# A change to a kernel

A Trainium2 kernel in raw Bass. Each change is traced through the code before it is run; then its result is given, and at the end why.

## The inputs

From the reference program:

~~~python
D_MODEL = 1024
BATCH = 1
SEQ = 1024
DEPTH = 1
DEC_BATCH = 8
DEC_SEQ = 16
PAST_LEN = 512
CHUNK = 64
Q_BLOCK = 128
N_HEADS = 8
QK_NOPE = 64
QK_ROPE = 32
V_HEAD = 64
Q_LORA = 256
KV_LORA = 128
ROPE_THETA = 10000.0
MLA_SCALE = (QK_NOPE + QK_ROPE) ** -0.5
CONV_WIDTH = 512
CONV_K = 3
MIX_WIDTH = N_HEADS * V_HEAD + CONV_WIDTH
IN_WIDTH = Q_LORA + KV_LORA + QK_ROPE + 3 * CONV_WIDTH
SPLITS = [Q_LORA, Q_LORA + KV_LORA, Q_LORA + KV_LORA + QK_ROPE,
          Q_LORA + KV_LORA + QK_ROPE + CONV_WIDTH, Q_LORA + KV_LORA + QK_ROPE + 2 * CONV_WIDTH]
N_MEM = 256
X_HEADS = 4
X_HEAD_DIM = D_MODEL // X_HEADS
X_SCALE = X_HEAD_DIM ** -0.5
N_GROUPS = 4
EXPERTS_PER_GROUP = 8
N_EXPERTS = N_GROUPS * EXPERTS_PER_GROUP
TOP_K = 2
D_EXPERT = 512
MOE_BLOCK = 128
ALPHA = (2 * DEPTH) ** 0.25
BETA = (8 * DEPTH) ** -0.25
LN_EPS = 1e-5
RMS_EPS = 1e-6
kernel_name = "hybrid_mla_shortconv_hiermoe_stream_step"
~~~

The reference program's inputs, by name, type and shape:

~~~text
x_prompt: float32 [1, 1024, 1024]
x_sample: float32 [8, 16, 1024]
cache_kv_latent: float32 [1, 8, 512, 128]
cache_k_rope: float32 [1, 8, 512, 32]
cache_conv: float32 [1, 8, 2, 512]
cache_mem_k: float32 [1, 8, 256, 4, 256]
cache_mem_v: float32 [1, 8, 256, 4, 256]
mem_prompt: float32 [1, 256, 1024]
w_in: float32 [1, 1024, 1952]
q_norm_g: float32 [1, 256]
kv_norm_g: float32 [1, 128]
w_uq: float32 [1, 256, 768]
w_ukv: float32 [1, 128, 1024]
conv_w: float32 [1, 3, 512]
w_out: float32 [1, 1024, 1024]
ln1_g: float32 [1, 1024]
ln1_b: float32 [1, 1024]
w_xq: float32 [1, 1024, 1024]
w_xk: float32 [1, 1024, 1024]
w_xv: float32 [1, 1024, 1024]
w_xo: float32 [1, 1024, 1024]
ln2_g: float32 [1, 1024]
ln2_b: float32 [1, 1024]
w_router_group: float32 [1, 1024, 4]
b_router_group: float32 [1, 4]
w_router_expert: float32 [1, 1024, 32]
b_router_expert: float32 [1, 4, 8]
w_exp_gate: float32 [1, 32, 1024, 512]
w_exp_up: float32 [1, 32, 1024, 512]
w_exp_down: float32 [1, 32, 512, 1024]
ln3_g: float32 [1, 1024]
ln3_b: float32 [1, 1024]
~~~

## The kernel

This version passes the check below. Parts that the changes do not touch are left out, as marked.

~~~python
import concourse.bass as bass
from concourse import mybir
from contextlib import ExitStack, contextmanager
def consts_table():
    import numpy as np
    p = np.arange(128)
    ident = np.eye(128, dtype=np.float32)
    tri = (p[:, None] < p[None, :]).astype(np.float32)
    ones = np.ones((128, 128), np.float32)
    half = 16
    inv = (np.float32(10000.0) ** (-np.arange(half, dtype=np.float32) / np.float32(half))).astype(np.float32)
    rope = np.zeros((128, 9, 64), np.float32)
# ... lines 13 to 18 left out
    slot = 2 * (128 * np.arange(9)[None, :, None] + p[:, None, None]) + np.arange(2)[None, None, :] + 1
    return np.ascontiguousarray(np.concatenate(
        [ident, tri, ones, rope.reshape(128, -1), iota, slot.reshape(128, -1).astype(np.float32)], 1), np.float32)
class Count:
    def __init__(self, name):
        self.name, self.fixed, self.local, self.turn = name, 0, 0, None
    def next(self, by=1):
        self.local += by
        return by
    def value(self):
        own = self.fixed + self.local
        return own if self.turn is None else own + self.turn[0] * self.turn[1]
# ... lines 31 to 36 left out
def encoder_layer_kernel(nc, A, O):
# ... lines 38 to 40 left out
    P, D, NT, PT = 128, 1024, 9, 8
    NB, ROWS, PAST = 8, 16, 512
    H, DN, DR, DV = 8, 64, 32, 64
    HW = DN + DR
    QL, KL, CW = 256, 128, 512
    INW = QL + KL + DR + 3 * CW
    XH, XD, MEM = 4, 256, 256
    NG, EG, NE, FE = 4, 8, 32, 512
    KT = D // P
# ... lines 50 to 73 left out
    def by_rows(name):
        return A[name].rearrange("l (k p) n -> p (l k) n", p=P)
    w_in_rows = by_rows("w_in")
# ... lines 77 to 79 left out
    memkT_dram = nc.dram_tensor("memory_keys_turned", [P, KT * MEM], f32).ap()
# ... lines 81 to 89 left out
    with ctx:
        def sb(name, shape, dt=f32):
            return ctx.enter_context(nc.sbuf_tensor(name, shape, dt))[tuple(slice(None) for _ in shape)]
# ... lines 93 to 99 left out
        with nc.sbuf_tensor("x_high0", [P, D], f32r) as first:
            x_high = [first[:, :]]
# ... lines 102 to 109 left out
        with nc.sbuf_tensor("x_high1", [P, D], f32r) as second:
            x_high.append(second[:, :])
# ... lines 112 to 127 left out
        ARENA, ROUNDED = 47872, 30720
        with nc.sbuf_tensor("arena", [P, ARENA], f32) as whole:
            arena = whole[:, :]
        with nc.sbuf_tensor("below", [P, 24576], f32) as lower:
            below = lower[:, :]
        LOWS, LAST_LOW = 39168 + 2 * D, 7 * 2 * INW + INW
        x_low = []
# ... lines 135 to 140 stand in the diff
        beside = sb("beside", [P, ARENA - ROUNDED])
        mixTs = beside[:, 46336 - ROUNDED:46336 - ROUNDED + 4 * P].rearrange("p (k c) -> p k c", k=4)
        def area(at, *dims):
            n = 1
            for d in dims:
                n *= d
            assert at + n <= ARENA, (at, dims)
            got, names = arena[:, at:at + n], "abc"[:len(dims)]
            if len(dims) == 1:
                return got
            return got.rearrange(f"p ({' '.join(names)}) -> p {' '.join(names)}",
                                 **{c: d for c, d in zip(names, dims)})
        def pair(at, *dims):
# ... lines 154 to 156 left out
            return [area(at + u * n, *dims) for u in (0, 1)]
        def aside(at, *dims):
# ... lines 159 to 161 left out
            got, names = beside[:, at - ROUNDED:at - ROUNDED + n], "abc"[:len(dims)]
# ... lines 163 to 165 left out
        memkT = area(KEEP + 2304, KT, MEM)
        memv = area(KEEP + 4352, 2, D)
        ATT = KEEP + 6400
        attn = area(KEEP + 2304, PT, H * DV)
        w_ukv = aside(31232, H, DN + DV)
        latT = aside(32256, NT * P)
        krTs = aside(33408, P)
# ... lines 173 to 181 stand in the diff
            return rounded[:, c * 2 * D + D:(c + 1) * 2 * D]
        w_in_high = [rounded[:, k * 2 * INW:k * 2 * INW + INW] for k in range(KT)]
        w_in_low = [rounded[:, k * 2 * INW + INW:(k + 1) * 2 * INW] for k in range(KT - 1)] + [w_in_last]
        w_in_raw = [(beside[:, at - ROUNDED:at - ROUNDED + INW], slot) for at, slot in ((43648, 0), (45600, 1), (32000, 2))]
        assert LOWS == WORK + 2 * D
        w_uq, x_a, qrow, cqT = area(33536, 2, H * HW), pair(35072, D), pair(37120, H * HW), pair(38656, 2, P)
        krT, gbs, us = aside(WORK, D), pair(40192, CW), pair(46720, CW)
        q_gain, kv_gain = area(43264, QL), area(43264 + QL, KL)
        rot_q = [(area(o, H, DR), area(o + H * DR, H, DR)) for o in (43648, 44160)]
        cqn, ckvn, krpad, sq_junk = pair(44672, QL), pair(45184, KL), pair(45440, HW), area(45632, QL)
        rot_k = [(area(o, 1, DR), area(o + DR, 1, DR)) for o in (45888, 45952)]
        qh, q_first = pair(WA + 16384, PT, HW), area(LOWS + D, PT, HW)
        pr, prT = pair(WORK + 4096, D), pair(WORK + 6144, PT, P)
        kT_hi, kT_lo, qT_hi, qT_lo = ([rounded[:, at + u * D:at + (u + 1) * D] for u in (0, 1)] for at in (0, 2 * D, 4 * D, 6 * D))
        SEEN = HW + PT
        latT_hi, latT_lo = (rounded[:, at:at + PT * P] for at in (KEEP, KEEP + D))
        wv_hi, wv_lo = (rounded[:, at:at + H * DV] for at in (KEEP + 2304, KEEP + 2304 + H * DV))
        wk_hi, wk_lo = (x_low[0][:, at:at + H * DN] for at in (0, H * DN))
        kr_all = area(WA + 16384, DN + NB * 4 * DR)
        lat_all, lat_new = area(WA + 18048, NB, 4 * KL), area(WA + 22144, NB, KL)
        q_s, pT_b = area(WA + 23168, H, HW), pair(WA + 23168, 5, P)
        wukT, ctxT = aside(VAL, H, P), aside(VAL + 2048, H, P)
        qabs, qTs = aside(VAL + 1024, NB, H, ROWS), aside(VAL + 3072, NB, H, ROWS)
        latTb, krTb, p_b = [aside(32256 + u * PAST, PAST) for u in (0, 1)], [aside(41216 + u * PAST, PAST) for u in (0, 1)], [area(at, PAST + ROWS) for at in (WA + 17472, 42240)]
        w_out_raw = [below[:, 8192 + k * D:8192 + (k + 1) * D] for k in range(KT)]
        ring = [below[:, at:at + D] for at in (16384, 17408, 18432, 19456)]
        ring += [beside[:, at - ROUNDED:at - ROUNDED + D] for at in (41216, 42240)]
        wq_raw = [(ring[k % 6], *((0, 112) if k < 6 else (k - 5, 32))) for k in range(KT)]
        wo_raw = [(ring[k % 4], *((3, 80) if k < 4 else (k - 4, (128, 48, 48, 96)[k - 4]))) for k in range(KT)]
        rows_hi, rows_lo = ([rounded[:, 20480 + u * 2048 + half * D:20480 + u * 2048 + half * D + D] for u in (0, 1)] for half in (0, 1))
        x1T = rounded[:, 20480:24576].rearrange("p (u s k c) -> p s k u c", u=2, s=2, k=KT)
        gain1, shift1 = area(KEEP, D), area(KEEP + D, D)
        xr, res = pair(VAL, D), pair(VAL + 2048, D)
        cv0, cv1 = area(VAL + 8192, 4, CW), area(39168, 4, CW)
        conv_rows = [area(at, CW) for at in (46848, 47360, 45312, 45824)]
        gain2 = area(46336, D)
        xa = [pair(43264, D)] + [pair(KEEP, D)] * 3
        oT = beside[:, ATT - ROUNDED:ATT - ROUNDED + NT * D].rearrange("p (t k c) -> p t k c", t=NT, k=KT)
        qxT_p, probs, probsT = area(40192, KT, 2 * P), pair(42240, D), area(44288, KT, 2 * P)
        q_sample, qxT_s = area(40192, D), conv_w[:, 0:2, :].rearrange("p a c -> p (a c)").rearrange("p (k c) -> p k c", k=KT)
        xr2, res2 = pair(KEEP, D), pair(26624, D)
        qx_b, px_b, pxT_b = area(28928, KT, 32), area(29184, MEM), area(29440, 2, P)
        x2T, po_b = area(29696, KT, P), area(28928 - 256, MEM)
        mk_b, mv_b, mkT_b = area(40192, 2, D), area(42240, 2, D), area(44288, KT, MEM)
        CH = 12
        w_raw = [beside[:, o:o + 4 * D] for o in (0, 8448, 12544)]
        gate_raw, up_raw = ([w_raw[g][:, at:at + 4 * FE] for g in (0, 1)] for at in (0, 4 * FE))
# ... lines 229 to 231 left out
        def as_both(part):
            return part.rearrange("p (s n) -> p s n", s=2)
        def halves(at, n):
            return [[rounded[:, at + (2 * u + s) * n:at + (2 * u + s + 1) * n] for s in (0, 1)] for u in (0, 1)]
        xT_parts, hidT_parts = halves(CH * 2 * D, D), halves(CH * 2 * D + 4 * D, FE)
        xg, yo = ([beside[:, at + u * D:at + (u + 1) * D] for u in (0, 1)] for at in (4 * D, 6 * D))
        hid = [conv_w[:, u, :] for u in (0, 1)]
        MORE = 2 * NT
        at = [36864]
        def route(*dims):
# ... lines 242 to 244 left out
            got, names = beside[:, at[0] - ROUNDED:at[0] - ROUNDED + size], "abc"[:len(dims)]
            at[0] += size
# ... lines 247 to 253 left out
        assert at[0] <= 39168
        at[0] = 47360
# ... lines 256 to 259 left out
        assert at[0] <= ARENA
        r_cmp, r_cmp2 = r_prod.rearrange("p k t e -> p (k t e)")[:, 0:NE * NT].rearrange("p (e t) -> p e t", t=NT), \
            r_prod.rearrange("p k t e -> p (k t) e")
        sel_slot = rounded[:, 26624:26624 + 2 * PT * P].rearrange("p (k t c) -> p k t c", k=2, t=PT)
        sel_blk = rounded[:, 28672:28672 + 2 * NT * NE].rearrange("p (k t e) -> p k t e", k=2, t=NT)
        sel_last = rounded[:, 29248:29248 + 2 * P].rearrange("p (k t c) -> p k t c", k=2, t=1)
        more_slot, more_blk = rounded[:, 26624:26624 + MORE * P].rearrange("p (n c) -> p n c", n=MORE), \
            rounded[:, 29248:29248 + 2 * MORE].rearrange("p (n c) -> p n c", c=2)
        xl = [area(WA + t * D, D) for t in range(NT)]
        gain3, shift3 = area(WA + 9 * D, D), area(WA + 10 * D, D)
        yk = [area(WA + (11 + 2 * t) * D, 2, D) for t in range(NT)]
# ... lines 271 to 274 left out
        T = [ctx.enter_context(nc.psum_tensor(f"T{u}", [P, 1024], f32)) for u in (0, 1)]
        M = [ctx.enter_context(nc.psum_tensor(f"M{u}", [P, 1024], f32)) for u in (0, 1)]
        gate_ps = [M[0][:, 0:512], T[1][:, 512:1024]]
        consts_in, mem_in = sem("consts_in"), sem("mem_in")
        win_lo_in, win_hi_in = sem("win_lo_in"), sem("win_hi_in")
        mem_ps, mem_act, mem_dve, mem_out = sem("mem_ps"), sem("mem_act"), sem("mem_dve"), sem("mem_out")
# ... lines 281 to 283 left out
        x_in = [sem(f"x_in{u}") for u in (0, 1)]
        xT_ps, xT_ready = sem("xT_ps"), sem("xT_ready")
        latent_ps, conv_ps = sem("latent_ps"), sem("conv_ps")
        sumsq_ready, rrms_ready, gates_ready = (sem(n) for n in ("sumsq_ready", "rrms_ready", "gates_ready"))
        w_high, w_low, xT_low = (sem(n) for n in ("w_high", "w_low", "xT_low"))
# ... lines 289 to 306 left out
        ring_in = [sem(f"ring_in{r}") for r in range(4)]
# ... lines 308 to 321 left out
        raw_in = [sem(f"raw_in{g}") for g in range(3)]
# ... lines 323 to 328 left out
        last_in = [sem(f"last_in{t}") for t in range(NT)]
# ... lines 330 to 333 left out
        def two(j):
            return [(2 * j, 0, j), (2 * j + 1, 1, j)]
# ... lines 336 to 340 left out
        def in_turn(tiles, first, second):
            for n, tile in enumerate(tiles):
# ... lines 343 to 347 left out
        def _(sp):
            for u in (0, 1):
                sp.sem_inc(gb_out[u], 16)
                sp.sem_inc(lat_out[u], 32)
                sp.sem_inc(u_out[u], 16)
# ... lines 353 to 364 stand in the diff
            for u in (0, 1):
                sp.dma_start(x_a[u], x_p[u * P:(u + 1) * P, :]).then_inc(x_in[u], 16)
            load_w_in(2)
            for dst, src in ((q_gain, A["q_norm_g"]), (kv_gain, A["kv_norm_g"]), (b_router[:, 0:NG], A["b_router_group"]),
                             (b_router[:, NG:], A["b_router_expert"].rearrange("l g e -> l (g e)"))):
# ... lines 370 to 391 stand in the diff
            sp.dma_start(us_dram[:, 0:2, :], cache_conv).then_inc(edge_out, 16)
            def store_rows(tiles):
                for t, u, n in tiles:
                    sp.wait_ge(gates_ready, t + 1)
# ... lines 396 to 411 left out
            with sp.Fori(0, 3) as j:
                for t, u, n in two(j):
                    sp.wait_ge(xT_ps, t + 1)
                    sp.dma_start(x_a[u], x_p[ds((t + 2) * P, P), :]).then_inc(x_in[u], 16)
                store_rows(two(j))
            sp.wait_ge(xT_ps, 7)
            sp.dma_start(x_a[0], x_s).then_inc(x_in[0], 16)
            store_rows(two(3))
# ... lines 420 to 440 left out
            w_out_rows, w_xq_rows, w_xo_rows = by_rows("w_out"), by_rows("w_xq"), by_rows("w_xo")
# ... lines 442 to 462 left out
            def load_x(t):
                if t > 1:
                    sp.wait_ge(norm_out[t % 2], 16 * (t // 2))
                sp.dma_start(xr[t % 2], tokens(x_p, x_s, t)).then_inc(x_in[t % 2], 16)
# ... lines 467 to 469 left out
            def load_xa(t, into):
                sp.wait_ge(norm_out[t % 2], 16 * (t // 2 + 1))
                sp.dma_start(into[t % 2], x1_dram[t * P:(t + 1) * P, :]).then_inc(x_in[t % 2], 16)
# ... lines 473 to 480 left out
            for k in range(6):
                sp.dma_start(wq_raw[k][0], w_xq_rows[:, k, :]).then_inc(ring_in[wq_raw[k][1]], 16)
            for t in range(PT - 1):
# ... lines 484 to 487 left out
                if t == PT - 3:
                    sp.wait_ge(conv_ready, PT)
                    for first in (0, 1):
                        sp.wait_ge(norm_out[first], 16)
# ... lines 492 to 498 stand in the diff
                sp.wait_ge(w_low, 2 * KT + k - 5)
                sp.dma_start(wq_raw[k][0], w_xq_rows[:, k, :]).then_inc(ring_in[wq_raw[k][1]], 16)
            store_x1(PT - 1)
            sp.wait_ge(rows_low, NT)
# ... lines 503 to 506 left out
            sp.wait_ge(w_low, 3 * KT)
            for k in range(4):
                sp.dma_start(wo_raw[k][0], w_xo_rows[:, k, :]).then_inc(ring_in[wo_raw[k][1]], 16)
# ... lines 510 to 512 left out
            for k in range(4, KT):
                sp.wait_ge(w_low, 3 * KT + k - 3)
                sp.dma_start(wo_raw[k][0], w_xo_rows[:, k, :]).then_inc(ring_in[wo_raw[k][1]], 16)
            def load_x1(t):
# ... lines 517 to 519 left out
                sp.dma_start(xr2[t % 2], x1_dram[t * P:(t + 1) * P, :]).then_inc(x_in[t % 2], 16)
# ... lines 521 to 543 left out
            def load_half(e, g):
                for src, raw in ((w_gate, gate_raw), (w_up, up_raw)):
                    sp.dma_start(raw[g], src[ds(e, 1), :, 4 * g:4 * g + 4, :].rearrange("e p k n -> p (e k n)")).then_inc(raw_in[g], 16)
# ... lines 547 to 553 left out
            def load_down(e):
                sp.dma_start(w_raw[2], w_down[ds(e, 1), :, :, :].rearrange("e p k n -> p (e k n)")).then_inc(raw_in[2], 16)
# ... lines 556 to 579 left out
            sp.wait_ge(ye_out[1], 16 * (NE // 2))
            sp.wait_ge(ye_out[0], 16 * more + 16 * (NE // 2))
            for t in range(NT):
                sp.dma_start(yk[t], ye_pairs[t * P:(t + 1) * P, :, :]).then_inc(last_in[t], 16)
            for n, t in enumerate(SEQ):
# ... lines 585 to 591 stand in the diff
            sp.wait_ge(norm_out[0], 16 * 10)
            sp.wait_ge(norm_out[1], 16 * 8)
        @block.tensor
        def _(pe):
            pe.sem_inc(ctx_ps, 2)
            def transposes(out, rows, n, width=P):
                for k in range(n):
                    got = nc.tensor.transpose(out[:, k * P:(k + 1) * P] if width == P else out[0:width, k * P:(k + 1) * P],
                                              rows[:, k * width:(k + 1) * width], ident)
                return got
            def product(out, lhsT, w, cols, halves=(0, 1)):
                for half, (c0, c1) in zip(halves, cols):
                    for k in range(KT):
                        w_k = w[k] if isinstance(w, list) else w[:, k, :]
                        got = nc.tensor.matmul(out[:, half * 512:half * 512 + c1 - c0], lhsT[:, k, :], w_k[:, c0:c1],
                                               start=(k == 0), stop=(k == KT - 1))
                return got
            BOTH = [(0, 512), (512, 1024)]
# ... lines 610 to 655 stand in the diff
                            for k in range(KT):
                                for part in parts:
                                    got = nc.tensor.matmul(T[u][:, c:c + CW], x[:, k * P:(k + 1) * P], part[k][:, GC + c:GC + c + CW],
                                                           start=(k == 0 and part is w_in_high and x is x_high[u]),
                                                           stop=(k == KT - 1 and x is x_low[u]))
# ... lines 661 to 673 left out
            with pe.Fori(0, PT // 2 - 1) as j:
                project(two(j))
                turn_x(two(j + 1))
            project(two(PT // 2 - 1))
            turn_x(LAST_TILE)
# ... lines 679 to 682 left out
            for c, dst in enumerate((T[0], T[1], M[0], M[1])):
                for i in (0, 1):
                    tile = slice((2 * c + i) * P, (2 * c + i + 1) * P)
# ... lines 686 to 695 left out
            def keys(h, c):
                out, head, rows = T[1][0:DN, 512:], slice(h * DN, (h + 1) * DN), slice(c * 512, (c + 1) * 512)
# ... lines 698 to 700 left out
            def scores(g):
# ... lines 702 to 710 left out
                q = slice(i * P, (i + 1) * P)
                for c in range(0, (i + 1) * P, 512):
                    c1 = min(c + 512, (i + 1) * P)
                    nc.tensor.matmul(T[n % 2][:, c:c1], qT_hi[u][0:SEEN, q], kT_hi[u][0:SEEN, c:c1], start=True, stop=False)
                    nc.tensor.matmul(T[n % 2][:, c:c1], qT_hi[u][0:HW, q], kT_lo[u][0:HW, c:c1], start=False, stop=False)
                    got = nc.tensor.matmul(T[n % 2][:, c:c1], qT_lo[u][0:HW, q], kT_hi[u][0:HW, c:c1], start=False, stop=True)
# ... lines 717 to 776 left out
            def turn_cache(b):
# ... lines 778 to 781 left out
                for c in range(4):
                    at = (4 * b + c) * DR
                    got = nc.tensor.transpose(T[1][0:HW, 512 + c * P:512 + (c + 1) * P], kr_all[:, at:at + HW], ident)
                got.then_inc(latb_ps, 1)
            def cache_scores(b):
                u, new = b % 2, slice(b * ROWS, (b + 1) * ROWS)
# ... lines 788 to 829 left out
            def three_products(out, hi, lo, k):
                for x, parts in ((hi, (high, low)), (lo, (high,))):
                    for c in (0, 512):
                        for part in parts:
                            got = nc.tensor.matmul(out[:, c:c + 512], x[k], part(k)[:, c:c + 512],
                                                   start=(k == 0 and x is hi and part is high), stop=(k == KT - 1 and x is lo))
                return got
            def chunks(rows):
# ... lines 838 to 849 left out
            def turn_x1(t, rows):
# ... lines 851 to 853 left out
                else:
                    pe.wait_ge(x_in[u], 16 * (2 * (5 - u) + t // 2))
                transposes(T[u if t > 1 else 1 - u], rows, KT).then_inc(rowsT_ps, 1)
            turn_mix(0)
            for t in range(NT):
# ... lines 859 to 863 left out
                if t == 0:
                    pe.wait_ge(w_low, 2 * KT)
                if t > 1:
                    pe.wait_ge(sum_done, t - 1)
                for k in range(KT):
                    got = three_products(M[u], chunks(rows_hi[u]), chunks(rows_lo[u]), k)
# ... lines 870 to 875 left out
            def first_queries(out):
                pe.wait_ge(rows_high, NT + 2)
                pe.wait_ge(rows_low, NT + 1)
                for k in range(KT):
                    pe.wait_ge(w_low, 2 * KT + k + 1)
# ... lines 881 to 901 left out
            def cross_scores(j):
# ... lines 903 to 905 left out
                for u in (0, 1):
# ... lines 907 to 910 left out
                    for h in range(XH):
                        for c in (0, 1):
                            got = nc.tensor.matmul(M[u][:, h * MEM:(h + 1) * MEM], qxT_p[:, 2 * h + c, u * P:(u + 1) * P], memkT[:, 2 * h + c, :],
# ... lines 914 to 971 left out
            def memory_scores(b):
# ... lines 973 to 975 left out
                for h in range(XH):
                    for c in (0, 1):
                        got = nc.tensor.matmul(T[1][h * 32:(h + 1) * 32, 0:MEM], qx_b[:, 2 * h + c, :], mkT_b[:, 2 * h + c, :],
# ... lines 979 to 998 left out
            def outward(t, ks):
                u = t % 2
                for k in ks:
# ... lines 1002 to 1008 left out
                    if t == 0:
                        pe.wait_ge(w_low, 3 * KT + k + 1)
                    got = three_products(M[u], chunks(rows_hi[u]), chunks(rows_lo[u]), k)
# ... lines 1012 to 1053 left out
            hi, lo = chunks(rows_hi[0]), chunks(rows_lo[0])
            for c in (0, 512):
                for k in range(KT):
                    for x, part in ((hi, high), (hi, low), (lo, high)):
                        got = nc.tensor.matmul(M[0][:, c:c + 512], x[k], part(k)[:, c:c + 512], start=(k == 0 and x is hi and part is high),
                                               stop=(k == KT - 1 and x is lo))
# ... lines 1060 to 1095 left out
            def split_product(out, x, w, c, first, last):
                for n, (xs, ws) in enumerate(((0, 0), (0, 1), (1, 0))):
# ... lines 1098 to 1192 left out
                    gate_up(b, 0, range(2, KT))
                    turn_hidden(b, 0)
                    down(b, 0)
            for _ in range(40):
# ... lines 1197 to 1203 stand in the diff
                for k in (0, 1):
                    for c in (0, 512):
                        got = nc.tensor.matmul(out[:, c:c + 512], diag[2 * n + k], yk[t][:, k, c:c + 512], start=(k == 0), stop=(k == 1))
                got.then_inc(picks_ps, 1)
        @block.scalar
# ... lines 1209 to 1236 stand in the diff
                    nc.scalar.activation(cqn[u], M[u][:, 0:QL], ACT.Square, scale=float(QL) ** -0.5, accum_out=sumsq[u][:, 0:1])
                    nc.scalar.activation(sq_junk[:, u * KL:(u + 1) * KL], M[u][:, QL:QL + KL], ACT.Square, scale=float(KL) ** -0.5,
                                         accum_out=sumsq[u][:, 1:2]).then_inc(sumsq_ready, 1)
                    act.wait_ge(gb_out[u], 16 * n + 16)
# ... lines 1241 to 1265 left out
            with act.Fori(0, PT // 2 - 1) as j:
                project(two(j))
                turn_x(two(j + 1))
            project(two(PT // 2 - 1))
            turn_x(LAST_TILE)
# ... lines 1271 to 1279 left out
            for c, src in enumerate((T[0], T[1], M[0], M[1])):
                act.wait_ge(value_ps, c + 1)
                nc.scalar.copy(value[:, 2 * c:2 * c + 2, :].rearrange("p i c -> p (i c)"), src[:, :]).then_inc(value_ready, 1)
            def queries_scaled(h):
                for half, src in enumerate((T[0], M[0])):
# ... lines 1285 to 1323 left out
            for b in range(NB):
# ... lines 1325 to 1331 left out
                if b > 0:
                    act.wait_ge(w_low, KT + b - 1)
                nc.scalar.copy(high(b), w_out_raw[b]).then_inc(w_high, 1)
# ... lines 1335 to 1356 left out
            for k in range(KT):
                raw, slot, landed = wq_raw[k]
                act.wait_ge(ring_in[slot], landed)
                act.wait_ge(w_used, k + 1)
                nc.scalar.copy(high(k), raw).then_inc(w_high, 1)
# ... lines 1362 to 1371 left out
            def split_out(chunks):
                for k in chunks:
                    raw, slot, landed = wo_raw[k]
                    act.wait_ge(ring_in[slot], landed)
                    act.wait_ge(w_used, KT + k + 1)
                    nc.scalar.copy(high(k), raw).then_inc(w_high, 1)
            queries(0, range(XH))
            for j in range(PT // 2):
# ... lines 1380 to 1384 left out
                for u in (0, 1):
                    act.wait_ge(negmax_ready, PT * H + 2 * j + u + 1)
                    for h in range(XH):
                        got = nc.scalar.activation(probs[u][:, h * MEM:(h + 1) * MEM], M[u][:, h * MEM:(h + 1) * MEM], ACT.Exp,
# ... lines 1389 to 1432 left out
            for t in range(PT):
# ... lines 1434 to 1445 left out
                nc.scalar.activation(px_b, T[1][:, 0:MEM], ACT.Exp, bias=negmax[0][:, 0:1], scale=1.0,
# ... lines 1447 to 1454 left out
            def split_gate_up(b, chunks):
                for c in chunks:
                    if c % 4 == 0:
                        act.wait_ge(raw_in[c // 4], 32 * b + 48 + 32)
# ... lines 1459 to 1463 left out
            def split_down(b, chunks):
                for c in chunks:
                    if c == 0:
                        act.wait_ge(raw_in[2], 16 * b + 32 + 16)
# ... lines 1468 to 1477 left out
            softmax(0, slice(0, PT))
            split_gate_up(0, range(KT))
            turn_x2(PT)
            softmax(1, slice(PT, NT))
# ... lines 1482 to 1550 left out
        def _(dve):
            step = Count("dve")
            dve.sem_inc(o_done, 2)
            dve.sem_inc(pT_ready, 1)
            dve.sem_inc(ctx_done, 2)
# ... lines 1556 to 1581 stand in the diff
                half = DR // 2
                cos = rope[:, ds(t, 1), 0:DR].to_broadcast([P, heads, DR])
                msin = rope[:, ds(t, 1), DR:DR + half].to_broadcast([P, heads, half])
                sin = rope[:, ds(t, 1), DR + half:].to_broadcast([P, heads, half])
                a, b = rot
# ... lines 1587 to 1591 left out
            def project(tiles):
# ... lines 1593 to 1602 left out
                for t, u, n in tiles:
                    if isinstance(t, int) and t == PT:
                        dve.wait_ge(att_high, 1)
                        take_low(latT_lo, latT[:, 0:PT * P], latT_hi).then_inc(kT_ready, 1)
                        dve.wait_ge(att_high, 2)
                        take_low(wv_lo.rearrange("p (h c) -> p h c", h=H), w_ukv[:, :, DN:], wv_hi.rearrange("p (h c) -> p h c", h=H)).then_inc(kT_ready, 1)
# ... lines 1609 to 1613 left out
            with dve.Fori(0, PT // 2 - 1) as j, step.loop(j, 4, PT // 2 - 1):
                project(two(j))
                turn_x(two(j + 1))
            project(two(PT // 2 - 1))
            turn_x(LAST_TILE)
            project(LAST_TILE)
            dve.wait_ge(att_high, 3)
            take_low(wk_lo.rearrange("p (h c) -> p h c", h=H), w_ukv[:, :, 0:DN], wk_hi.rearrange("p (h c) -> p h c", h=H)).then_inc(kT_ready, 1)
            dve.wait_ge(att_high, 4)
            take_low(kT_lo[0][DN:HW, :], krT[DN:HW, :], kT_hi[0][DN:HW, :]).then_inc(kT_ready, 1)
            def keys_low(h, c):
                dve.wait_ge(att_high, 4 + 4 * h + 3 * c + 1)
                cols = slice(c * 512, (c + 1) * 512)
                take_low(kT_lo[h % 2][0:DN, cols], T[1][0:DN, 512:], kT_hi[h % 2][0:DN, cols]).then_inc(kT_ready, 1)
            def queries_low(h):
                for half, src in enumerate((T[0], M[0])):
                    dve.wait_ge(att_high, 4 + 4 * h + half + 2)
                    cols = slice(half * 512, (half + 1) * 512)
# ... lines 1632 to 1673 left out
            for b in range(NB):
# ... lines 1675 to 1683 left out
                dve.wait_ge(w_high, KT + b + 1)
                take_low(low(b), w_out_raw[b], high(b)).then_inc(w_low, 1)
# ... lines 1686 to 1701 left out
            def mix_low(t):
                u = t % 2
                dve.wait_ge(rows_high, t + 1)
                if t < PT:
                    take_low(rows_lo[u], T[u][:, :], rows_hi[u]).then_inc(rows_low, 1)
                else:
                    take_low(rows_lo[u][:, 0:512], mixTs.rearrange("p k c -> p (k c)"), rows_hi[u][:, 0:512])
                    take_low(rows_lo[u][:, 512:], T[u][:, 512:], rows_hi[u][:, 512:]).then_inc(rows_low, 1)
            def add_first(t):
                dve.wait_ge(x_in[t % 2], 16 * (5 - t % 2 + t // 2 + 1))
# ... lines 1712 to 1722 left out
            def turn_x1(t, n):
                dve.wait_ge(rows_high, NT + n + 1)
                take_low(x1T[:, 1, :, t % 2, :], T[t % 2 if t > 1 else 1 - t][:, :].rearrange("p (k c) -> p k c", k=KT), x1T[:, 0, :, t % 2, :]).then_inc(rows_low, 1)
            for k in range(KT):
                dve.wait_ge(w_high, 2 * KT + k + 1)
                take_low(low(k), wq_raw[k][0], high(k)).then_inc(w_low, 1)
# ... lines 1729 to 1732 left out
            def split_out(chunks):
                for k in chunks:
                    dve.wait_ge(w_high, 3 * KT + k + 1)
                    take_low(low(k), wo_raw[k][0], high(k)).then_inc(w_low, 1)
# ... lines 1737 to 1739 left out
            for j in range(PT // 2):
# ... lines 1741 to 1749 left out
                for u in (0, 1):
# ... lines 1751 to 1754 left out
                    nc.vector.tensor_tensor(weights, weights, xsum[u][:, :].unsqueeze(2).to_broadcast([P, XH, MEM]),
# ... lines 1756 to 1814 left out
            def split_gate_up(b, chunks):
                for c in chunks:
                    dve.wait_ge(gu_high, 8 * b + c + 1)
                    take_low(as_both(low(c)), both_raw(c), as_both(high(c))).then_inc(gu_low, 1)
            def split_down(b, chunks):
                for c in chunks:
                    dve.wait_ge(down_high, 4 * b + c + 1)
                    take_low(low(8 + c), down_raw[:, c, :], high(8 + c)).then_inc(down_low, 1)
            for t in range(NT):
                u = t % 2
                if t < PT:
# ... lines 1826 to 1832 left out
                    nc.vector.tensor_reduce(negmax[0][:, 0:1], T[1][:, 0:MEM], AX.X, ALU.max, negate=True).then_inc(sb_negmax, 1)
# ... lines 1834 to 1838 left out
                else:
                    add_logits(PT - 1)
                    pick_experts(slice(0, PT), PT)
                    split_gate_up(0, (0,))
                    dve.wait_ge(product_ps, NT + PT)
                    dve.wait_ge(x_in[u], 16 * (3 * (5 - u) + t // 2))
# ... lines 1845 to 1858 left out
                dve.wait_ge(x_in[u], 16 * (3 * (5 - u) + t // 2))
# ... lines 1860 to 1862 left out
            def find_slots(tiles, nt, part, out):
                hot, rank = r_hot[:, :, tiles, :], r_rank[:, :, tiles]
                dve.wait_ge(rank_ps, part + 1)
                counted = (T[1][:, 0:PT * NE], T[1][:, 512:512 + NE])[part].rearrange("p (t e) -> p t e", e=NE)
# ... lines 1867 to 1874 left out
            find_slots(slice(0, PT), PT, 0, sel_slot)
            add_logits(PT)
            pick_experts(slice(PT, NT), 1)
            find_slots(slice(PT, NT), 1, 1, sel_last)
# ... lines 1879 to 1882 left out
            def gathered_low(b, u):
                dve.wait_ge(xgT_high, b + 1)
                take_low(xT_parts[u][1], T[0][:, :], xT_parts[u][0]).then_inc(xgT_low, 1)
# ... lines 1886 to 1888 left out
            def hidden_low(b, u):
                dve.wait_ge(hidT_high, b + 1)
                take_low(hidT_parts[u][1], T[1][:, 0:512], hidT_parts[u][0]).then_inc(hidT_low, 1)
# ... lines 1892 to 1962 left out
            for n, t in enumerate(BY_PE):
# ... lines 1964 to 1967 left out
            def sum_rows(p):
                u, t = p % 2, SEQ[p]
                if t in BY_PE:
                    dve.wait_ge(picks_ps, BY_PE.index(t) + 1)
# ... lines 1972 to 1978 stand in the diff
                dve.wait_ge(sum_done, NORMS + p + 1)
                nc.vector.tensor_scalar(negmean[p % 3], moments[u][:, 0:1], -1.0 / (32 * D), None, ALU.mult).then_inc(logits_done, 1)
            def shift_of(p):
                u = p % 2
# ... lines 1983 to 2019 left out
        def _(pool):
# ... lines 2021 to 2023 left out
            pool.wait_ge(w_low, KT)
# ... lines 2025 to 2036 left out
            with pool.Fori(0, PT // 2) as j, step.loop(j, 2, PT // 2):
                latents(two(j))
# ... lines 2039 to 2151 left out
_INS = ['x_prompt', 'x_sample', 'cache_kv_latent', 'cache_k_rope', 'cache_conv', 'cache_mem_k', 'cache_mem_v',
        'mem_prompt', 'w_in', 'q_norm_g', 'kv_norm_g', 'w_uq', 'w_ukv', 'conv_w', 'w_out', 'ln1_g', 'ln1_b',
        'w_xq', 'w_xk', 'w_xv', 'w_xo', 'ln2_g', 'ln2_b', 'w_router_group', 'b_router_group',
# ... lines 2155 to 2178 left out
~~~

## The check

Each version is built for the chip and then run in the instruction-level simulator with its race detector on. The run must end, and the outputs must be finite and agree with the reference within bounds. A version can fail by a data race, a semaphore race, a deadlock, NaN or inf, wrong values, a read of memory that it has not written, or a refusal by the build. The simulator fills memory that was never written with NaN and refuses most reads of bytes that still belong to an earlier tile. The race detector takes semaphore waits and drains, with what follows from them, as order. Queue order serves between TensorE's matmuls and transposes, except in the row-tile case below; on another engine it does not order a compute instruction's write after an earlier compute instruction's read, whatever the distance. It also counts as data races, when nothing orders them, two engines on one PSUM bank and 32-partition quadrant, reads included; two matmuls from different row tiles of one tiling mode into one bank and quadrant; and two Pool instructions in which different Q7 cores both read or both write the same 16 partitions, the cores being counted from each operand's start partition. A wait on an engine's compute instruction covers its earlier compute instructions. Most reads of SBUF or PSUM bytes last written under another tensor's name are refused, padding included.

## Change 1, to the kernel above

~~~diff
--- before.py
+++ after.py
@@ -135,6 +135,8 @@
         with nc.sbuf_tensor("below_lows", [P, LOWS], f32), nc.sbuf_tensor("x_low0", [P, D], f32r) as first, \
                 nc.sbuf_tensor("x_low1", [P, D], f32r) as second:
             x_low += [first[:, :], second[:, :]]
+        with nc.sbuf_tensor("below_mem", [P, 37120], f32), nc.sbuf_tensor("mem_parts", [P, 4 * D], f32r) as parts:
+            memT_lo, memT_hi = ([parts[:, (2 * s + c) * D:(2 * s + c + 1) * D] for c in (0, 1)] for s in (0, 1))
         with nc.sbuf_tensor("below_w_in_last", [P, LAST_LOW], f32), nc.sbuf_tensor("w_in_last_low", [P, INW], f32r) as last:
             w_in_last = last[:, :]
         rounded = sb("rounded", [P, ROUNDED], f32r)
@@ -173,9 +175,16 @@
         VAL = ATT + 4096
         value = area(VAL, PT, H * DV)
         WORK = VAL + 4096
-        mem, memT, memk = area(37120, 2, D), area(39168, 2, KT, P), area(41216, 2, D)
-        memv_first, memkT_first = area(39168, 2, D), area(37120, KT, MEM)
-        w_xk, w_xv = area(15616, KT, D), area(23808, KT, D)
+        mem, memk, memv_first = area(37120, 2, D), area(41216, 2, D), area(39168, 2, D)
+        memkT_first = [area(at, KT, P) for at in (30720, 33952)]
+        KEYS, VALUES = 16000, 7808
+        MEM_CHUNKS = [KEYS + k * D for k in range(KT)] + [VALUES + k * D for k in reversed(range(KT))]
+        mem_w_raw, mem_w_lo = ([x[:, at:at + D] for at in MEM_CHUNKS] for x in (below, rounded))
+        mem_w_hi = [rounded[:, KEYS + KT * D + i % 4 * D:KEYS + KT * D + (i % 4 + 1) * D] for i in range(2 * KT)]
+        CHUNK_USED = [3 + i + (2 if i >= KT + 3 else 0) for i in range(2 * KT)]
+        CHUNK_HIGH = [2] + [3 + i for i in range(1, 2 * KT)]
+        CHUNK_LOW = [2] + [3 + i + (2 if i >= KT + 2 else 0) + (2 if i >= KT + 5 else 0) for i in range(1, 2 * KT)]
+        W_IN_ORDER = (0, 1, 5, 4, 3, 2, 6, 7)
         def high(c):
             return rounded[:, c * 2 * D:c * 2 * D + D]
         def low(c):
@@ -353,12 +362,16 @@
                 sp.sem_inc(q_out[u], 16)
             sp.dma_start(ident, A["tables"][:, 0:P]).then_inc(mem_in, 16)
             sp.dma_start(mem, mem_rows).then_inc(mem_in, 16)
+            def load_memory_weight(at, name, q, landed):
+                sp.dma_start(below[:, at + 2 * q * D:at + (2 * q + 2) * D].rearrange("p (k n) -> p k n", k=2),
+                             by_rows(name)[:, 2 * q:2 * q + 2, :]).then_inc(landed[q], 16)
             for q in range(4):
-                sp.dma_start(w_xk[:, 2 * q:2 * q + 2, :], by_rows("w_xk")[:, 2 * q:2 * q + 2, :]).then_inc(ring_in[q], 16)
-            sp.dma_start(w_xv, by_rows("w_xv")).then_inc(win_hi_in, 16)
-            def load_w_in(k):
-                raw, slot = w_in_raw[k % 3]
-                sp.dma_start(raw, w_in_rows[:, k, :]).then_inc(raw_in[slot], 16)
+                load_memory_weight(KEYS, "w_xk", q, ring_in)
+            for q in (3, 2, 1, 0):
+                load_memory_weight(VALUES, "w_xv", q, last_in)
+            def load_w_in(n):
+                raw, slot = w_in_raw[n % 3]
+                sp.dma_start(raw, w_in_rows[:, W_IN_ORDER[n], :]).then_inc(raw_in[slot], 16)
             load_w_in(0)
             load_w_in(1)
             sp.dma_start(tables[:, P:], A["tables"][:, P:]).then_inc(consts_in, 16)
@@ -370,22 +383,25 @@
                 sp.dma_start(dst, src.to_broadcast([P, dst.shape[1]])).then_inc(consts_in, 16)
             sp.dma_start(w_router[:, :, 0:NG], by_rows("w_router_group")).then_inc(consts_in, 16)
             sp.dma_start(w_router[:, :, NG:], by_rows("w_router_expert")).then_inc(consts_in, 16)
-            for k in range(3, 7):
-                sp.wait_ge(w_low, k - 2)
-                load_w_in(k)
-            sp.wait_ge(mem_dve, 2)
+            sp.wait_ge(w_low, 1)
+            load_w_in(3)
+            sp.wait_ge(mem_dve, 14)
             sp.dma_start(mem_k_out, memk).then_inc(mem_out, 16)
-            sp.wait_ge(w_low, 5)
-            load_w_in(7)
+            sp.wait_ge(w_low, 2)
+            load_w_in(4)
+            sp.wait_ge(mem_out, 16)
+            for c in (0, 1):
+                sp.wait_ge(mem_dve, 18 + c)
+                sp.dma_start(memkT_dram.rearrange("p (k m) -> p k m", k=KT)[:, :, c * P:(c + 1) * P], memkT_first[c]).then_inc(mem_out, 16)
+            for n in (5, 6, 7):
+                sp.wait_ge(w_low, n - 2)
+                load_w_in(n)
             sp.wait_ge(w_low, 6)
-            sp.wait_ge(win_hi_in, 16)
+            sp.wait_ge(mem_out, 48)
             sp.dma_start(w_uq, by_rows("w_uq")).then_inc(win_hi_in, 16)
-            sp.wait_ge(mem_out, 16)
-            sp.wait_ge(mem_dve, 4)
-            sp.dma_start(memkT_dram, memkT_first.rearrange("p k c -> p (k c)")).then_inc(mem_out, 16)
-            sp.wait_ge(mem_ps, 8)
+            sp.wait_ge(mem_ps, 20)
             sp.dma_start(w_ukv, A["w_ukv"].rearrange("l p (h c) -> p (l h) c", h=H)).then_inc(win_lo_in, 16)
-            sp.wait_ge(mem_act, 4)
+            sp.wait_ge(mem_act, 20)
             sp.dma_start(mem_v_out, memv_first).then_inc(mem_out, 16)
             sp.wait_ge(pads_ready, 1)
             sp.dma_start(u_dram[0:2, :], zero_row).then_inc(edge_out, 16)
@@ -492,7 +508,7 @@
                         sp.dma_start(xa[0][first], x1_dram[first * P:(first + 1) * P, :]).then_inc(mem_in, 16)
             sp.wait_ge(rowsT_ps, PT)
             sp.wait_ge(mem_in, 64)
-            sp.wait_ge(mem_out, 48)
+            sp.wait_ge(mem_out, 64)
             sp.dma_start(memkT.rearrange("p k c -> p (k c)"), memkT_dram).then_inc(mem_in, 16)
             sp.dma_start(memv, mem_v_out).then_inc(mem_in, 16)
             for k in (6, 7):
@@ -585,7 +601,7 @@
                 sp.wait_ge(y_ready, n + 1)
                 sp.dma_start(tokens(y_p, y_s, t), xl[t]).then_inc(y_out, 16)
             sp.wait_ge(y_out, 16 * NT)
-            sp.wait_ge(mem_out, 48)
+            sp.wait_ge(mem_out, 64)
             sp.wait_ge(edge_out, 16 * (4 + NB))
             sp.wait_ge(lat_out[0], 32 + 32 * 5)
             sp.wait_ge(lat_out[1], 32 + 32 * 4)
@@ -610,46 +626,57 @@
             pe.wait_ge(mem_in, 32)
             for c in (0, 1):
                 transposes(T[c], mem[:, c, :], KT).then_inc(mem_ps, 1)
-            pe.wait_ge(mem_act, 2)
-            for k in range(KT):
-                if k % 2 == 0:
-                    pe.wait_ge(ring_in[k // 2], 16)
+            def memory_product(i, out):
+                k = i if i < KT else 2 * KT - 1 - i
+                piece = slice(k * P, (k + 1) * P)
+                pe.wait_ge(mem_act, CHUNK_HIGH[i])
+                pe.wait_ge(mem_dve, CHUNK_LOW[i])
                 for c in (0, 1):
+                    if i == 0 and c == 1:
+                        pe.wait_ge(mem_act, 3)
+                        pe.wait_ge(mem_dve, 3)
                     for c0, c1 in BOTH:
-                        got = nc.tensor.matmul(M[c][:, c0:c1], memT[:, c, k, :], w_xk[:, k, c0:c1], start=(k == 0), stop=(k == KT - 1))
-            got.then_inc(mem_ps, 2)
-            pe.wait_ge(win_hi_in, 16)
-            product(T[0], memT[:, 0, :, :], w_xv, BOTH).then_inc(mem_ps, 1)
-            pe.wait_ge(mem_dve, 2)
-            for c, out in ((0, T[1]), (1, M[0])):
-                transposes(out, memk[:, c, :], KT).then_inc(mem_ps, 1)
+                        nc.tensor.matmul(out[c][:, c0:c1], memT_hi[c][:, piece], mem_w_hi[i][:, c0:c1], start=(i % KT == 0), stop=False)
+                        nc.tensor.matmul(out[c][:, c0:c1], memT_hi[c][:, piece], mem_w_lo[i][:, c0:c1], start=False, stop=False)
+                        got = nc.tensor.matmul(out[c][:, c0:c1], memT_lo[c][:, piece], mem_w_hi[i][:, c0:c1], start=False, stop=(i % KT == KT - 1))
+                got.then_inc(mem_ps, 1)
+            for i in range(KT):
+                memory_product(i, M)
+            for i in range(KT, KT + 3):
+                memory_product(i, T)
+            for c in (0, 1):
+                pe.wait_ge(mem_dve, 13 + c)
+                transposes(M[c], memk[:, c, :], KT).then_inc(mem_ps, 1)
+            for i in (KT + 3, KT + 4):
+                memory_product(i, T)
+            for u in (0, 1):
+                pe.wait_ge(x_in[u], 16)
+                pe.wait_ge(mem_dve, 18 + u)
+                transposes(M[u], x_a[u], KT).then_inc(xT_ps, 1)
+            for i in range(KT + 5, 2 * KT):
+                memory_product(i, T)
             def turn_x(tiles):
                 for t, u, n in tiles:
                     pe.wait_ge(x_in[u], 16 * n + 16)
                     pe.wait_ge(q_rows, t + 1)
                     transposes(T[u], x_a[u], KT).then_inc(xT_ps, 1)
-            pe.wait_ge(mem_act, 3)
-            pe.wait_ge(mem_dve, 3)
-            turn_x(two(0))
-            product(M[1], memT[:, 1, :, :], w_xv, BOTH).then_inc(mem_ps, 1)
-            pe.wait_ge(mem_dve, 4)
-            pe.wait_ge(win_hi_in, 32)
+            pe.wait_ge(xT_low, 2)
+            pe.wait_ge(win_hi_in, 16)
             def project(tiles):
                 for t, u, n in tiles:
                     pe.wait_ge(xT_ready, t + 1)
-                    if u == 1:
-                        pe.wait_ge(mem_act, 4)
                     for x, parts in ((x_high[u], (w_in_high, w_in_low)), (x_low[u], (w_in_high,))):
                         if x is x_low[u]:
                             pe.wait_ge(xT_low, t + 1)
-                        for k in range(KT):
-                            pe.wait_ge(w_low, k + 1)
+                        for n_k, k in enumerate(W_IN_ORDER):
+                            pe.wait_ge(w_low, n_k + 1)
                             for at, c0, c1 in ((0, 0, GB), (512, GB, GC)):
                                 for part in parts:
                                     got = nc.tensor.matmul(M[u][:, at:at + c1 - c0], x[:, k * P:(k + 1) * P], part[k][:, c0:c1],
-                                                           start=(k == 0 and part is w_in_high and x is x_high[u]),
-                                                           stop=(k == KT - 1 and x is x_low[u]))
+                                                           start=(n_k == 0 and part is w_in_high and x is x_high[u]),
+                                                           stop=(n_k == KT - 1 and x is x_low[u]))
                     got.then_inc(latent_ps, 1)
+                pe.wait_ge(mem_act, 20)
                 for t, u, n in tiles:
                     for c in (0, CW):
                         for x, parts in ((x_high[u], (w_in_high, w_in_low)), (x_low[u], (w_in_high,))):
@@ -1197,7 +1224,7 @@
                 nc.tensor.matmul(T[0][:, 0:512], hidT_parts[1][0][:, 0:P], hidT_parts[1][0], start=True, stop=True)
             pe.wait_ge(wukT_ready, 2)
             for n, t in enumerate(BY_PE):
-                pe.wait_ge(last_in[t], 16)
+                pe.wait_ge(last_in[t], 32 if t < 4 else 16)
                 if n > 1:
                     pe.wait_ge(sum_done, NORMS + SEQ.index(BY_PE[n - 2]) + 1)
                 out = T[n % 2]
@@ -1209,28 +1236,50 @@
         def _(act):
             act.sem_inc(q_rows, 2)
             act.sem_inc(exp_done, 2)
-            for c in (0, 1):
+            def split_w_in(n):
+                raw, slot = w_in_raw[n % 3]
+                act.wait_ge(raw_in[slot], 16 * (n // 3 + 1))
+                nc.scalar.copy(w_in_high[W_IN_ORDER[n]], raw).then_inc(w_high, 1)
+            def memory_turned(c):
                 act.wait_ge(mem_ps, c + 1)
-                nc.scalar.copy(memT[:, c, :, :].rearrange("p k c -> p (k c)"), T[c][:, :]).then_inc(mem_act, 1)
-            def split_w_in(chunks):
-                for k in chunks:
-                    raw, slot = w_in_raw[k % 3]
-                    act.wait_ge(raw_in[slot], 16 * (k // 3 + 1))
-                    nc.scalar.copy(w_in_high[k], raw).then_inc(w_high, 1)
+                nc.scalar.copy(memT_hi[c], T[c][:, :]).then_inc(mem_act, 1)
+            def memory_weight(i):
+                act.wait_ge(ring_in[i // 2] if i < KT else last_in[(2 * KT - 1 - i) // 2], 16)
+                if i >= 4:
+                    act.wait_ge(mem_ps, CHUNK_USED[i - 4])
+                nc.scalar.copy(mem_w_hi[i], mem_w_raw[i]).then_inc(mem_act, 1)
             def turn_x(tiles):
                 for t, u, n in tiles:
                     act.wait_ge(xT_ps, t + 1)
                     nc.scalar.copy(x_high[u], T[u][:, :]).then_inc(xT_ready, 1)
-            split_w_in(range(4))
-            act.wait_ge(mem_ps, 4)
-            split_w_in((4, 5))
-            act.wait_ge(mem_ps, 5)
-            nc.scalar.copy(memv_first[:, 0, :], T[0][:, :]).then_inc(mem_act, 1)
-            turn_x(two(0))
-            act.wait_ge(mem_ps, 8)
-            split_w_in((6, 7))
-            nc.scalar.copy(memv_first[:, 1, :], M[1][:, :]).then_inc(mem_act, 1)
-            act.wait_ge(mem_out, 48)
+            memory_turned(0)
+            memory_weight(0)
+            memory_turned(1)
+            for i in range(1, KT + 1):
+                memory_weight(i)
+            split_w_in(0)
+            for i in (KT + 1, KT + 2, KT + 3):
+                memory_weight(i)
+            split_w_in(1)
+            memory_weight(KT + 4)
+            act.wait_ge(mem_ps, 10)
+            split_w_in(2)
+            memory_weight(KT + 5)
+            act.wait_ge(mem_ps, CHUNK_USED[KT])
+            split_w_in(3)
+            memory_weight(KT + 6)
+            memory_weight(KT + 7)
+            for u in (0, 1):
+                act.wait_ge(xT_ps, u + 1)
+                nc.scalar.copy(x_high[u], M[u][:, :]).then_inc(xT_ready, 1)
+            act.wait_ge(mem_ps, CHUNK_USED[KT + 4])
+            split_w_in(4)
+            act.wait_ge(mem_ps, 20)
+            for n in (5, 6, 7):
+                split_w_in(n)
+            for c in (0, 1):
+                nc.scalar.copy(memv_first[:, c, :], T[c][:, :]).then_inc(mem_act, 1)
+            act.wait_ge(mem_out, 64)
             def project(tiles):
                 for t, u, n in tiles:
                     act.wait_ge(latent_ps, t + 1)
@@ -1556,26 +1605,49 @@
             dve.sem_inc(logits_done, 2)
             def take_low(out, x, highs):
                 return nc.vector.tensor_tensor(out, x, highs.bitcast(f32), ALU.subtract)
-            def split_w_in(chunks):
-                for k in chunks:
-                    dve.wait_ge(w_high, k + 1)
-                    take_low(w_in_low[k], w_in_raw[k % 3][0], w_in_high[k]).then_inc(w_low, 1)
+            def split_w_in(n):
+                dve.wait_ge(w_high, n + 1)
+                take_low(w_in_low[W_IN_ORDER[n]], w_in_raw[n % 3][0], w_in_high[W_IN_ORDER[n]]).then_inc(w_low, 1)
+            def memory_turned(c):
+                dve.wait_ge(mem_act, (1, 3)[c])
+                take_low(memT_lo[c], T[c][:, :], memT_hi[c]).then_inc(mem_dve, 1)
+            def memory_weight(i):
+                dve.wait_ge(mem_act, CHUNK_HIGH[i])
+                take_low(mem_w_lo[i], mem_w_raw[i], mem_w_hi[i]).then_inc(mem_dve, 1)
             def turn_x(tiles):
                 for t, u, n in tiles:
                     dve.wait_ge(xT_ready, t + 1)
                     take_low(x_low[u], T[u][:, :], x_high[u]).then_inc(xT_low, 1)
-            split_w_in(range(3))
-            dve.wait_ge(mem_ps, 4)
+            memory_turned(0)
+            memory_weight(0)
+            memory_turned(1)
+            for i in range(1, KT + 1):
+                memory_weight(i)
+            split_w_in(0)
+            memory_weight(KT + 1)
+            dve.wait_ge(mem_ps, 10)
             for c in (0, 1):
                 nc.vector.tensor_copy(memk[:, c, :], M[c][:, :]).then_inc(mem_dve, 1)
-            split_w_in((3,))
-            for c, out in ((0, T[1]), (1, M[0])):
-                dve.wait_ge(mem_ps, 6 + c)
-                nc.vector.tensor_copy(memkT_first[:, :, c * P:(c + 1) * P], out[:, :].rearrange("p (k c) -> p k c", k=KT)).then_inc(mem_dve, 1)
-            split_w_in((4,))
+            memory_weight(KT + 2)
+            memory_weight(KT + 3)
+            split_w_in(1)
+            memory_weight(KT + 4)
+            for c in (0, 1):
+                dve.wait_ge(mem_ps, 14 + c)
+                nc.vector.tensor_copy(memkT_first[c], M[c][:, :].rearrange("p (k c) -> p k c", k=KT)).then_inc(mem_dve, 1)
+            split_w_in(2)
+            memory_weight(KT + 5)
+            split_w_in(3)
+            memory_weight(KT + 6)
+            memory_weight(KT + 7)
             dve.wait_ge(mem_out, 16)
-            turn_x(two(0))
-            split_w_in(range(5, KT))
+            for u in (0, 1):
+                dve.wait_ge(xT_ready, u + 1)
+                take_low(x_low[u], M[u][:, :], x_high[u]).then_inc(xT_low, 1)
+            for n in (4, 5, 6):
+                split_w_in(n)
+            dve.wait_ge(mem_out, 48)
+            split_w_in(7)
             dve.wait_ge(consts_in, 16 * 7)
             dve.wait_ge(pads_ready, 1)
             def turn_rows(t, x, heads, rot):
@@ -1972,7 +2044,7 @@
                     nc.vector.scalar_tensor_tensor(xl[t], xl[t], 1.0, T[BY_PE.index(t) % 2][:, :], ALU.mult, ALU.add,
                                                    accum_out=moments[u][:, 0:1]).then_inc(sum_done, 1)
                 else:
-                    dve.wait_ge(last_in[t], 16)
+                    dve.wait_ge(last_in[t], 32 if t < 4 else 16)
                     then(nc.vector.scalar_tensor_tensor(xl[t], yk[t][:, 0, :], gates[:, 0, t:t + 1], xl[t], ALU.mult, ALU.add))
                     nc.vector.scalar_tensor_tensor(xl[t], yk[t][:, 1, :], gates[:, 1, t:t + 1], xl[t], ALU.mult, ALU.add,
                                                    accum_out=moments[u][:, 0:1]).then_inc(sum_done, 1)
~~~

### Trace

1. Hunks in order.
 - SBUF: adds `mem_parts` (f32r, word 37120, 4096 words).
 - Areas: `memkT_first` becomes two areas. Raw weight chunks sit in `below`, low parts in `rounded` at the same offsets, and high parts in a four-slot ring. Three count tables and `W_IN_ORDER` are added.
 - SP: weights come as eight DMAs on `ring_in` and `last_in`. The loads of `w_in` are reordered, and memkT goes out as two DMAs.
 - `mem_out` totals become 64.
 - PE: products are split into three. The first two x tiles are turned in M, and the `w_in` order changes.
 - `last_in` waits become 32 for t < 4 (PE and DVE).
 - ACT and DVE preambles are rewritten.

2. Counts of `mem_ps`. The turns give 1 and 2, products 0–7 give 3–10, products 8–10 give 11–13, the memk transposes give 14 and 15, products 11–12 give 16–17, and products 13–15 give 18–20. `CHUNK_USED` is 3+i below 11 and 5+i from 11: 10→13, 11→16, 15→20. These agree.

3. Counts of `mem_act`. Turn 0 gives 1, weight 0 gives 2, turn 1 gives 3, weight i gives 3+i up to 18, and the memv copies give 19 and 20. `CHUNK_HIGH` agrees, and so do the waits for 20.

4. Counts of `mem_dve`. The start gives 1, 2, 3; weights 1–9 give 4–12; memk gives 13, 14; weights 10–12 give 15–17; memkT gives 18, 19; weights 13–15 give 20–22. `CHUNK_LOW[10]` = 15, `[12]` = 17, `[13]` = 20. SP's waits for 14 and `18 + c` name the right copies.

5. Does `mem_parts` overwrite `mem` too soon? Low parts take 37120–39168, exactly `mem`; high parts take 39168–41216. DVE writes `memT_lo[0]` after `mem_act` 1, which followed `mem_ps` 1, so the transposes of `mem[:, 0, :]` are done. `memT_lo[1]` waits for 3, which followed `mem_ps` 2. `memv_first` overlays the high parts, and ACT writes it after `act.wait_ge(mem_ps, 20)`. The allocation "below_mem" of 37120 words puts the tensor at that offset, like `x_low` with `LOWS` = 41216.

6. Product 0, c = 0 needs high 2 and low 2, which cover memT parts 0. Before c = 1 it waits for 3 and 3. Product 8 writes T with `mem_act` 11 and `mem_dve` 11, both past the reads of T by `memory_turned`. Each bank's first matmul has start set only at `i % KT == 0` on the high-by-high term, and the other terms add. The transposes between go to M while the group in T is open, which is another set of banks.

7. Ring reuse: weight 4 waits for `CHUNK_USED[0]` = 3. PE's product 0 had waited for DVE's low part, so both readers of slot 0 are finished. The last, weight 15, waits for `CHUNK_USED[11]` = 16. `take_low` runs in place with raw read under `below` (last written by its DMA) and the result read by PE under `rounded`; the names hold. Ranges: keys 16000–24192 within 24576, values 7808–16000, ring 24192–28288.

8. Does a `w_in` split overwrite live weights? INW is 1952, so chunk k starts at 3904k. Chunks 0 and 1 end at 7808 and touch nothing. Chunk 5 (19520–23424) lies in keys; ACT waits for `mem_ps` 10. Chunk 4 (15616–19520) also takes the end of values k = 7, which is i = 8; ACT waits for `CHUNK_USED[KT]` = 11. Chunk 3 (11712–15616) meets values k = 3 (10880–11904), i = 12; ACT waits for `CHUNK_USED[12]` = 17. Chunks 2, 6 and 7 follow `mem_ps` 20. DVE's low halves follow through `w_high`.

9. Last low part: `w_in_last` is 29280–31232 and `memkT_first[0]` 30720–31744. `dve.wait_ge(mem_out, 48)` stands before `split_w_in(7)`. Could 48 be met otherwise? The memkT DMAs are issued after SP sees 16, and the memv DMA after SP sees 48, so 48 means both landed. `memkT_first[1]` (33952–34976) lies clear of raw slot 2 (32000–33952) and `x_a` (35072). `w_uq` (33536–35072) and `w_ukv` (31232–32256) follow SP's waits for `w_low` 6, which frees slot 2's second use, and `mem_out` 48.

10. M banks. Keys are read by DVE (13, 14), and each transpose waits for `13 + c`. Those are read out (18, 19), and each x transpose waits for `18 + u`. ACT's copy and DVE's subtraction on M are ordered by `xT_ready`, and `project` waits for `xT_low` 2. T is read by ACT's memv copies, and conv products wait for `mem_act` 20. `x_low` overlays `memk` (41216–43264): DVE waits for `mem_out` 16 and has already seen `mem_ps` 15.

11. Deadlock? ACT's weights 9–11 wait for products 5–7, which need only earlier chunks. DVE waits for `mem_ps` 10 after weight 9, and product 7 needs nothing later. Product 10 needs 15, after the memk copies; the transposes need 13 and 14. Product 12 needs 17, after split 1, whose raw chunk was loaded at the start. DVE's wait for 15 needs PE only past product 10. SP's load 3 needs `w_low` 1; load 4 needs 2; loads 5–7 need 3–5, after `mem_dve` 19. ACT's split 3 needs load 3, split 4 needs load 4. DVE's wait for 48 needs SP's two stores, before load 5. `mem_out` 64 needs `mem_act` 20, which precedes ACT's wait for it. No cycle appears.

12. DMA counts: `raw_in` slots still end at 48, 48, 32. `ring_in` still gets 16 each. Values k = 15−i sit in quarter (15−i)//2, as the ACT wait indexes `last_in`. `last_in[0..3]` hold 16, so the later waits of 32 are right. `win_hi_in` now totals 16 with PE waiting for 16; any hidden wait on it cannot be seen.

13. DRAM layout: half c is stored at `k*256 + c*128`, matching `memkT` as [KT, MEM]. The final load waits for 64. In `project`, `W_IN_ORDER` matches `w_low` counts `n_k + 1`, and start/stop use `n_k`. Precision: three of four terms are kept, as the kernel does for `w_in`; the dropped low-by-low term is small.

14. Forecast: the counts, overlays and bank turns all close. The riskiest access is chunk 3 of `w_in` over the values chunk at 10880–11904, closed by `act.wait_ge(mem_ps, CHUNK_USED[KT + 4])`. What remains is a hidden wait on a changed total. A pass is expected.

Verdict before the run: it passes the check (chance of passing: 84 in 100).

### Result

The version passed the check.

## Why change 1 passed

A near version failed with a semaphore race:

~~~text
SemaphoreRace: Activation (I-10018) waits for semaphore $178 ring_in0 >= 16, which can be met by SP (I-62) (incremented it to 16) and also by SP (I-69) (incremented it to 32): on hardware the wait may pass after either.
~~~

From that version to this one (the hunks that bear on the fault; one other is left out):

~~~diff
--- before.py
+++ after.py
@@ -363,11 +363,11 @@
             sp.dma_start(ident, A["tables"][:, 0:P]).then_inc(mem_in, 16)
             sp.dma_start(mem, mem_rows).then_inc(mem_in, 16)
-            def load_memory_weight(at, name, q):
+            def load_memory_weight(at, name, q, landed):
                 sp.dma_start(below[:, at + 2 * q * D:at + (2 * q + 2) * D].rearrange("p (k n) -> p k n", k=2),
-                             by_rows(name)[:, 2 * q:2 * q + 2, :]).then_inc(ring_in[q], 16)
+                             by_rows(name)[:, 2 * q:2 * q + 2, :]).then_inc(landed[q], 16)
             for q in range(4):
-                load_memory_weight(KEYS, "w_xk", q)
+                load_memory_weight(KEYS, "w_xk", q, ring_in)
             for q in (3, 2, 1, 0):
-                load_memory_weight(VALUES, "w_xv", q)
+                load_memory_weight(VALUES, "w_xv", q, last_in)
             def load_w_in(n):
                 raw, slot = w_in_raw[n % 3]
@@ -1225,5 +1225,5 @@
             pe.wait_ge(wukT_ready, 2)
             for n, t in enumerate(BY_PE):
-                pe.wait_ge(last_in[t], 16)
+                pe.wait_ge(last_in[t], 32 if t < 4 else 16)
                 if n > 1:
                     pe.wait_ge(sum_done, NORMS + SEQ.index(BY_PE[n - 2]) + 1)
@@ -1245,5 +1245,5 @@
                 nc.scalar.copy(memT_hi[c], T[c][:, :]).then_inc(mem_act, 1)
             def memory_weight(i):
-                act.wait_ge(ring_in[(i if i < KT else 2 * KT - 1 - i) // 2], 16 if i < KT else 32)
+                act.wait_ge(ring_in[i // 2] if i < KT else last_in[(2 * KT - 1 - i) // 2], 16)
                 if i >= 4:
                     act.wait_ge(mem_ps, CHUNK_USED[i - 4])
@@ -2045,5 +2045,5 @@
                                                    accum_out=moments[u][:, 0:1]).then_inc(sum_done, 1)
                 else:
-                    dve.wait_ge(last_in[t], 16)
+                    dve.wait_ge(last_in[t], 32 if t < 4 else 16)
                     then(nc.vector.scalar_tensor_tensor(xl[t], yk[t][:, 0, :], gates[:, 0, t:t + 1], xl[t], ALU.mult, ALU.add))
                     nc.vector.scalar_tensor_tensor(xl[t], yk[t][:, 1, :], gates[:, 1, t:t + 1], xl[t], ALU.mult, ALU.add,
~~~

The easiest place to break was the landing count of the weights. All eight loads are issued by SP with no wait between them, so a w_xk load and a w_xv load can be in flight together.

The near version counted both on `ring_in[q]` and had ACT wait for 16 on the key half. Its message names SP I-62 (to 16) and I-69 (to 32) against one wait on `ring_in0`. These are likely the q = 0 loads of w_xk and w_xv: four key loads take 62 to 65, and the order `(3, 2, 1, 0)` puts q = 0 at 69.

The rule behind the message: a wait must not be meetable by an increment that it did not count and that is ordered neither after the wait nor after the increments it counted. The Trainium skill, on why a DMA increments by 16, gives the chip's reason: engines finish independently, so a later DMA's early increments can fill an earlier one's count.

This version passes `landed`, giving `ring_in` to the keys and `last_in` to the values, and ACT waits for 16 on the one concerned. Only one preamble load touches each. The later loads of `yk` on `last_in` stand behind SP's waits on `ye_out`, and their readers wait for `32 if t < 4 else 16`.

The trace in hindsight. The forecast was right. Step 12 decided it: `ring_in` gets 16 each, `last_in[0..3]` hold 16, and the later waits are 32. It recounted the totals but did not ask whether a second load could meet the first wait, which is the fault of the near version; step 9 did ask that, for `mem_out` 48.

Steps 12 and 14 left open a hidden wait on a changed total; the pass settles that for the simulator. Step 14's riskiest access, chunk 3 over 10880–11904, is closed by a wait for 17, but was not where the near version broke.

To carry over. When a change splits one load into several DMAs that reuse semaphores, check for each wait that every increment of that semaphore that it does not count is ordered after the wait or after the increments that it counts. Then raise the later waits on the borrowed semaphores by what was added.
